# Hybrid trunk layer with gated convolutions, memory attention and normalised output projection

A Trainium2 kernel in Tile, and a series of changes to it. Each change is traced through the code, then its result is given.

The kernel transposes the input tokens into `hh` and `hl`, a high and a low half per block of 128 model channels, and TensorE projects them block by block in three passes that accumulate in PSUM. The first `NHEAD` blocks start on columns that are not yet normalised: `take` multiplies their results by the token factors in `rrow`, and `rescale` later normalises the stored columns. ScalarE and VectorE evacuate each PSUM bank into gates, convolution inputs, queries and gated outputs, most of them tiles of one tag with `NBIG` slots. Side work such as weight splits, attention and layer norm sits in the queue `steps`, popped twice per pass by `side()`, while the convolution taps are issued by `run_taps` after each projection. The framework derives semaphores and slot releases from the order in which the code traces reads and writes.

## The inputs

The reference program's inputs, by name, type and shape:

~~~text
x_prompt: float32 [1, 1024, 1024]
x_sample: float32 [8, 8, 1024]
state_conv_a: float32 [1, 8, 2, 384]
state_conv_b: float32 [1, 8, 30, 384]
cache_mem_k: float32 [1, 8, 256, 4, 64]
cache_mem_v: float32 [1, 8, 256, 4, 64]
mem_prompt: float32 [1, 256, 1024]
g_norm: float32 [1, 1024]
w_in: float32 [1, 1024, 3200]
w_conv_a: float32 [1, 3, 384]
b_conv_a: float32 [1, 384]
w_conv_b: float32 [1, 31, 384]
b_conv_b: float32 [1, 384]
ln_g: float32 [1, 384]
ln_b: float32 [1, 384]
w_out: float32 [1, 1024, 1024]
g_mem: float32 [1, 1024]
w_mem_k: float32 [1, 1024, 256]
w_mem_v: float32 [1, 1024, 256]
g_final: float32 [1024]
~~~

## The kernel

This version passes the check below. Parts that the changes do not touch are left out, as marked.

~~~python
from collections import deque
from contextlib import ExitStack
import concourse.bass as bass
import concourse.tile as tile
from concourse import mybir
from concourse._compat import with_exitstack
from concourse.masks import make_identity
F32 = mybir.dt.float32
F32R = mybir.dt.float32r
AF = mybir.ActivationFunctionType
ALU = mybir.AluOpType
AX = mybir.AxisListType
D = 1024
KT = 8
SEQ = 1024
NB = 8
NS = 64
NT = SEQ + NS
NMEM = 256
EPS = 1e-6
SCALE = 0.125
NBIG = 45
A0, A1, A2, A3, A4, A5 = 2, 9, 5, 3, 3, 1
S0, S1, S2, S3 = 4, 7, 6, 2
L0, L1, L2 = 1, 3, 2
T1, T2, T3 = 2, 2, 3
TAPPRI = 100
WARM = 8
HEAD = [(0, 256), (256, 384), (640, 448)]
REST = [(0, 384), (384, 384), (768, 320)]
NHEAD = 4
RAW = 640
@with_exitstack
def hybrid_trunk_kernel(
    ctx: ExitStack,
    tc: tile.TileContext,
    x_prompt, x_sample, state_conv_a, state_conv_b, cache_mem_k, cache_mem_v, mem_prompt,
    g_norm, w_in, w_conv_a, b_conv_a, w_conv_b, b_conv_b, ln_g, ln_b, w_out, g_mem,
    w_mem_k, w_mem_v, g_final,
    y_prompt, y_sample, nca_p, ncb_p, nmk, nmv, nca_s, ncb_s,
):
    nc = tc.nc
    S, G, T = nc.scalar, nc.gpsimd, nc.tensor
    last_v = [None]
    class Vector:
        def __getattr__(self, op):
            f = getattr(nc.vector, op)
            def call(*a, **k):
                r = f(*a, **k)
                last_v[0] = r.ins
                return r
            return call
    V = Vector()
    cst = ctx.enter_context(tc.tile_pool(name="cst", bufs=1))
    sml = ctx.enter_context(tc.tile_pool(name="sml", bufs=3))
    big = ctx.enter_context(tc.tile_pool(name="big", bufs=NBIG))
    mmp = ctx.enter_context(tc.tile_pool(name="mmp", bufs=4, space=bass.MemoryType.PSUM))
    sdp = ctx.enter_context(tc.tile_pool(name="sdp", bufs=4, space=bass.MemoryType.PSUM))
    uid = [0]
    def nm(s):
        uid[0] += 1
        return f"{s}_{uid[0]}"
    def B(s, dt=F32, cols=NT):
        return big.tile([128, cols], dt, tag="b", name=nm(s))
    def SD():
        return sdp.tile([128, 512], F32, tag="s", name=nm("sd"))
    def MM():
        return mmp.tile([128, 512], F32, tag="m", name=nm("mm"))
    def SM(s, cols):
        return sml.tile([128, cols], F32, tag=f"{s}{cols}", name=nm(s))
    pe_t, dve_t = [0.0], [0.0]
    steps, taps = deque(), deque()
    def mm(out, lhsT, rhs, start, stop, cost):
        T.matmul(out, lhsT, rhs, start=start, stop=stop)
        pe_t[0] += cost
    def mm3(out, lhs, rhs, n, first, last):
        mm(out, lhs[0], rhs[0], first, last, max(n / 2.4, 107))
    def tr(out, in_, n):
        T.transpose(out, in_, ident[:n, :n])
        pe_t[0] += 107
    def dv(ns):
        dve_t[0] += ns
    def run_taps(n):
        if not taps:
            return
        anchor = last_v[0]
        with tc.issue_after(anchor), tc.high_priority(offset=-TAPPRI):
            for _ in range(min(n, len(taps))):
                taps.popleft()()
    def taps_per(n):
        return 3 if n < NHEAD else T1 if n < 11 else T2 if n < 13 else T3
    def side():
        if steps:
            f = steps.popleft()
            if f is not None:
                f()
    def mk(f, *a):
        return lambda: f(*a)
    def flush_steps():
        while steps:
            side()
    epst = cst.tile([128, 1], F32, name="epst")
    warm = cst.tile([128, 1], F32, name="warm")
    ident = cst.tile([128, 128], F32, name="ident")
    identr = cst.tile([128, 128], F32R, name="identr")
    graw = cst.tile([8, 128], F32, name="graw")
    gT = cst.tile([128, 16], F32, name="gT")
    prm = [cst.tile([128, 54], F32, name=f"prm{j}") for j in range(3)]
    u_s = [cst.tile([128, 334], F32, name=f"us{j}") for j in range(3)]
    s_s = [cst.tile([128, 82], F32, name=f"ss{j}") for j in range(3)]
    qblk = cst.tile([128, 2, NB, 32], F32, name="qblk")
    gf = [None]
    def rstd_chain(ss, n, mean_n, rows=128):
        y = SM("y", n)
        S.activation(y[:rows], ss, AF.Sqrt, bias=epst[:rows], scale=1.0 / mean_n)
        v = SM("v", n)
        V.tensor_scalar(v[:rows], ss, 1.0 / mean_n, EPS, ALU.mult, ALU.add)
        y0 = SM("y0", n)
        V.reciprocal(y0[:rows], y[:rows])
        t = SM("t", n)
        V.tensor_tensor(t[:rows], y0[:rows], v[:rows], ALU.mult)
        t2 = SM("t2", n)
        V.tensor_tensor(t2[:rows], t[:rows], y0[:rows], ALU.mult)
        t3 = SM("t3", n)
        V.tensor_scalar(t3[:rows], t2[:rows], -0.5, 1.5, ALU.mult, ALU.add)
        dv(800)
        return y0, t3
    hh = [None] * KT
    hl = [None] * KT
    xt = [None] * 9
    xrows = [128] * 8 + [64]
    xcols = [i * 128 for i in range(9)]
    groups = [[0, 1], [2, 3, 4], [5, 6, 7, 8]]
    def x_src(i):
        return x_prompt[0, i * 128:(i + 1) * 128, :] if i < 8 else x_sample.rearrange("b t d -> (b t) d")
    def x_load(i):
        xt[i] = xt[i] or B("x", cols=D)
        if xrows[i] < 128:
            G.memset(xt[i][xrows[i]:], 0.0)
        nc.sync.dma_start(xt[i][:xrows[i]], x_src(i))
    class Norm:
        def __init__(self, ts, rows):
            self.ts, self.rows, self.n = ts, rows, len(ts)
            self.ss = SM("ss", self.n)
            if min(rows) < 128:
                G.memset(self.ss, 1.0)
        def square(self, i):
            r = self.rows[i]
            junk = B("junk", cols=D)
            S.activation(junk[:r], self.ts[i][:r], AF.Square, accum_out=self.ss[:r, i:i + 1])
        def square_v(self, i):
            junk = B("junk", cols=D)
            V.tensor_tensor_reduce(
                junk, self.ts[i], self.ts[i], 1.0, 0.0, ALU.mult, ALU.add, self.ss[:, i:i + 1]
            )
            dv(1130)
        def chain(self):
            self.y0, self.t3 = rstd_chain(self.ss, self.n, D)
        def factor(self):
            self.f = SM("f", self.n)
            V.tensor_tensor(self.f, self.y0, self.t3, ALU.mult)
        def scale_act(self, i):
            r, t = self.rows[i], self.ts[i]
            S.activation(t[:r], t[:r], AF.Copy, scale=self.f[:r, i:i + 1])
        def scale(self, i, eng=None):
            r, t = self.rows[i], self.ts[i]
            (eng or V).tensor_scalar(t[:r], t[:r], self.y0[:r, i:i + 1], self.t3[:r, i:i + 1], ALU.mult, ALU.mult)
            if eng is None:
                dv(660)
    def x_half(i, h, q):
        if h == 0:
            xt[i] = B("x", cols=D)
        q.dma_start(xt[i][:, h * 512:h * 512 + 512], x_src(i)[:, h * 512:h * 512 + 512])
    def rescale(k):
        a, b = hh[k][:, :RAW], hl[k][:, :RAW]
        t = B("t", cols=RAW)
        V.tensor_tensor(t, a.bitcast(F32), b.bitcast(F32), ALU.add)
        V.tensor_tensor(t, t, rrow[0], ALU.mult)
        S.copy(a, t)
        V.tensor_sub(b, t, a.bitcast(F32))
        dv(1900)
    def gm_T():
        ps = SD()
        T.transpose(ps[:, 0:8], graw, ident[:8, :8])
        V.tensor_copy(gT[:, 8:16], ps[:, 0:8])
    def x_T(c, k):
        x_ev(c, k, x_tr(c, k))
    def x_tr(c, k):
        off, n = HEAD[c]
        ps = SD()
        for i in groups[c]:
            o = xcols[i] - off
            tr(ps[:, o:o + 128], xt[i][:, k * 128:(k + 1) * 128], 128)
        return ps
    def x_ev(c, k, ps):
        x_ev_hi(c, k, ps)
        x_ev_lo(c, k, ps)
    def x_ev_hi(c, k, ps):
        off, n = HEAD[c]
        S.activation(hh[k][:, off:off + n], ps[:, :n], AF.Copy, scale=gT[:, k:k + 1])
    def x_ev_lo(c, k, ps):
        off, n = HEAD[c]
        V.scalar_tensor_tensor(
            hl[k][:, off:off + n], ps[:, :n], gT[:, k:k + 1],
            hh[k][:, off:off + n].bitcast(F32), ALU.mult, ALU.subtract,
        )
        dv(n / 0.96 + 130)
# ... lines 208 to 216 left out
    NCT = len(order)
    raw, whi, wlo = {}, {}, {}
    hrw, hwh, hwl = [None] * 4, [None] * 4, [None] * 4
    def hsl(k):
        return slice((k % 2) * 512, (k % 2) * 512 + 512)
    def hw_load(k, q=nc.sync):
        if k % 2 == 0:
            hrw[k // 2] = B("wr", cols=D)
        c0 = order[0][2] * 128
        q.dma_start(hrw[k // 2][:, hsl(k)], w_in[0, k * 128:(k + 1) * 128, c0:c0 + 512])
    def hw_hi(k, copy):
        if k % 2 == 0:
            hwh[k // 2] = B("wh", F32R, D)
            hwl[k // 2] = B("wl", F32R, D)
        c0 = (k % 2) * 512
        for a in (range(c0, c0 + 512, 256) if k == 0 else ()):
            copy(hwh[0][:, a:a + 256], hrw[0][:, a:a + 256])
        if k:
            copy(hwh[k // 2][:, hsl(k)], hrw[k // 2][:, hsl(k)])
    def hw_lo(k):
        V.tensor_sub(hwl[k // 2][:, hsl(k)], hrw[k // 2][:, hsl(k)], hwh[k // 2][:, hsl(k)].bitcast(F32))
        dv(602)
    def w_block(n, k, lo):
        if n < NHEAD:
            o = (k % 2) * 512 + n * 128
            return (hwl if lo else hwh)[k // 2][:, o:o + 128]
        return (wlo if lo else whi)[n][:, k * 128:(k + 1) * 128]
    def w_load(n):
        if n >= NCT:
            return
        c0 = order[n][2] * 128
        raw[n] = B("wr", cols=D)
        nc.sync.dma_start(
            raw[n].rearrange("p (k c) -> p k c", k=KT),
            w_in[0, :, c0:c0 + 128].rearrange("(k p) c -> p k c", p=128),
        )
    def split(dst_hi, dst_lo, src, a, b):
        S.copy(dst_hi[:, a:b], src[:, a:b])
        V.tensor_sub(dst_lo[:, a:b], src[:, a:b], dst_hi[:, a:b].bitcast(F32))
        dv((b - a) / 0.96 + 69)
    def w_hi(n, copy):
        whi[n] = B("wh", F32R, D)
        wlo[n] = B("wl", F32R, D)
        for a in (0, 512):
            copy(whi[n][:, a:a + 512], raw[n][:, a:a + 512])
    def w_lo(n):
        for a in (0, 512):
            V.tensor_sub(wlo[n][:, a:a + 512], raw[n][:, a:a + 512], whi[n][:, a:a + 512].bitcast(F32))
            dv(602)
    def w_split(n, half):
        if n >= NCT:
            return
        if half == 0:
            whi[n] = B("wh", F32R, D)
            wlo[n] = B("wl", F32R, D)
        split(whi[n], wlo[n], raw[n], half * 512, half * 512 + 512)
# ... lines 273 to 275 left out
    def tb(ap):
        return ap.rearrange("p (b t) -> p t b", b=NB)
    def queue_taps(j):
        w = prm[j][:, W31:W31 + 31]
        def tap(k):
            if k == 0:
                accB[j] = B("accB")
            acc = accB[j][:, :SEQ]
            src = u_p[j][:, k:k + SEQ]
            if k == 0:
                V.tensor_scalar(acc, src, w[:, 0:1], prm[j][:, BB:BB + 1], ALU.mult, ALU.add)
            else:
                V.scalar_tensor_tensor(acc, src, w[:, k:k + 1], acc, ALU.mult, ALU.add)
            dv(1200)
        reds = []
        def products(k0, nk):
            pr = B("prod", cols=D)
            p3 = pr[:, :nk * NS].rearrange("p (k i) -> p k i", i=NS)
            for k in range(nk):
                src = u_s[j][:, (k0 + k) * NB:(k0 + k) * NB + NS]
                S.activation(p3[:, k, :], src, AF.Copy, scale=w[:, k0 + k:k0 + k + 1])
            r = sml.tile([128, NS], F32, tag="red", name=nm("red"), bufs=2)
            V.reduce_sum(r, pr[:, :nk * NS].rearrange("p (k i) -> p i k", i=NS), axis=AX.X)
            dv(1000)
            reds.append(r)
        def total():
            V.scalar_tensor_tensor(
                tb(accB[j][:, SEQ:]), reds[0].rearrange("p (t b) -> p t b", b=NB), prm[j][:, BB:BB + 1],
                reds[1].rearrange("p (t b) -> p t b", b=NB), ALU.add, ALU.add,
            )
            dv(200)
        for k in range(31):
            taps.append(mk(tap, k))
            if k == 10:
                taps.append(mk(products, 0, 16))
            if k == 20:
                taps.append(mk(products, 16, 15))
        taps.append(total)
    sig = [None] * 3
    s_p = [None] * 3
    cgt = [None]
    tA = [None] * 3
    Q = [None] * 4
    aO = [None] * 2
    mh, ml = [None] * KT, [None] * KT
    ms = [None]
    def chunks(n):
        return HEAD if n < NHEAD else REST
    def pieces(ch):
        off, n = ch
        np_ = min(off + n, SEQ) - off
        return off, n, np_, n - np_
    rawc, rrow = [False], [None]
    def take(dst, ps, off, n):
        if rawc[0]:
            V.tensor_tensor(dst, ps[:, :n], rrow[0][:, off:off + n], ALU.mult)
            dv(n / 0.96 + 70)
        else:
            S.copy(dst, ps[:, :n])
    def us_new(j):
        return u_s[j][:, 240:304].rearrange("p (t b) -> p t b", b=NB)
    def ev_a(c, ps, j):
        off, n, p, s = pieces(c)
        if c[0] == 0:
            u_p[j] = B("u")
            G.memset(u_p[j][:, 0:30], 0.0)
        take(u_p[j][:, 30 + off:30 + off + p], ps, off, p)
        if s:
            S.copy(us_new(j), tb(ps[:, p:n]))
    def ev_g(c, ps, j):
# ... lines 346 to 348 left out
        if j == 0:
            take(sig[j][:, off:off + n], ps, off, n)
            if s:
                S.activation(sig[0], sig[0], AF.Sigmoid)
                V.tensor_tensor(u_p[0][:, 30:30 + SEQ], u_p[0][:, 30:30 + SEQ], sig[0][:, :SEQ], ALU.mult)
                dv(1140)
        else:
            S.activation(sig[j][:, off:off + n], ps[:, :n], AF.Sigmoid)
            u = u_p[j][:, 30 + off:30 + off + p]
# ... lines 358 to 364 left out
    def ev_q(c, ps, j):
# ... lines 366 to 368 left out
                Q[2 * j + i] = B("Q", F32R, SEQ)
        qs = [(Q[2 * j + i], slice(64 * i, 64 * i + 64), slice(64 - 64 * i, 128 - 64 * i)) for i in range(2)]
        for i, (q, a, b) in enumerate(qs):
            S.copy(q[a, off:off + p], ps[a, :p])
            if s:
                h = 2 * j + i
                S.copy(qblk[a, j, :, h * 8:h * 8 + 8], ps[a, p:n].rearrange("p (b t) -> p b t", b=NB))
        for q, a, b in qs:
            V.tensor_sub(q[b, off:off + p], ps[a, :p], q[a, off:off + p].bitcast(F32))
            dv(p / 0.96 + 70)
    def ev_cg(c, ps, j):
        off, n, _, _ = pieces(c)
        if cgt[0] is None or (c[0] == 0 and j):
            cgt[0] = B("cg")
        take(cgt[0][:, off:off + n], ps, off, n)
    def ev_v(c, ps, j):
        off, n, p, s = pieces(c)
        if c[0] == 0:
            s_p[j] = B("s")
            G.memset(s_p[j][:, 0:2], 0.0)
        V.tensor_tensor(s_p[j][:, 2 + off:2 + off + p], ps[:, :p], cgt[0][:, off:off + p], ALU.mult)
        dv(p / 0.96 + 70)
        if s:
            V.tensor_tensor(
                s_s[j][:, 16:80].rearrange("p (t b) -> p t b", b=NB),
                tb(ps[:, p:n]), tb(cgt[0][:, SEQ:NT]), ALU.mult,
            )
            V.tensor_copy(s_s[j][:, 80:82], s_p[j][:, SEQ:SEQ + 2])
            conv_a(j)
    def conv_a(j):
        if True:
# ... lines 400 to 403 left out
            def ssl(k):
                return s_s[j][:, k * NB:k * NB + NS].rearrange("p (t b) -> p t b", b=NB)
            V.tensor_scalar(o, s_p[j][:, 0:SEQ], ws[0], b, ALU.mult, ALU.add)
            V.tensor_scalar(os_, ssl(0), ws[0], b, ALU.mult, ALU.add)
            for k in (1, 2):
                V.scalar_tensor_tensor(o, s_p[j][:, k:k + SEQ], ws[k], o, ALU.mult, ALU.add)
                V.scalar_tensor_tensor(os_, ssl(k), ws[k], os_, ALU.mult, ALU.add)
            dv(4000)
    def ev_bg(c, ps, j):
        off, n, _, _ = pieces(c)
        V.tensor_tensor(tA[j][:, off:off + n], ps[:, :n], tA[j][:, off:off + n], ALU.mult)
        dv(n / 0.96 + 70)
# ... lines 416 to 434 left out
    def evac(n, c, ps):
        kind, j, _ = order[n]
        c = chunks(n)[c]
        rawc[0] = n < NHEAD and c[0] < RAW
        if kind == "zA":
            ev_z(c, ps, j, tA[j])
        elif kind == "zB":
            ev_z(c, ps, 3 + j, accB[j])
        elif kind == "zX":
            ev_z(c, ps, 6 + j, aO[j])
        else:
            {"g": ev_g, "a": ev_a, "q": ev_q, "cg": ev_cg, "v": ev_v, "bg": ev_bg}[kind](c, ps, j)
    def pass_k(n, c, ps, p, k, last=2):
        off, N = chunks(n)[c]
        h = hl if p == 2 else hh
        mm(
            ps[:, :N], w_block(n, k, p == 1), h[k][:, off:off + N],
            p == 0 and k == 0, p == last and k == KT - 1, N / 2.4,
        )
    def pass_(n, c, ps, p):
        for k in range(KT):
            pass_k(n, c, ps, p, k)
            if k in (3, 7):
                side()
    def proj(n, c):
        ps = MM()
        for p in range(3):
            pass_(n, c, ps, p)
        evac(n, c, ps)
        run_taps(taps_per(n))
    stb = [None] * 2
    prw = [None]
    def load_params():
# ... lines 468 to 481 left out
        G.memset(qblk, 0.0)
    def params_T(j):
        ps = SD()
        cs = slice(j * 128, j * 128 + 128)
# ... lines 486 to 504 left out
    KH, KL = [None], [None]
    def mem_load():
        for i in range(2):
            mt[i] = B("mem", cols=D)
            nc.sync.dma_start(mt[i], mem_prompt[0, i * 128:(i + 1) * 128, :])
    def mem_norm():
        n = Norm(mt, [128, 128])
        for i in range(2):
            n.square(i)
        n.chain()
        for i in range(2):
            n.scale(i)
# ... lines 517 to 533 left out
    def wm_load(q):
        wm["r", q] = B("wmr", cols=D)
        r = wm["r", q].rearrange("p (a c) -> p a c", a=2)
        nc.sync.dma_start(r[:, :, 0:256], w_mem_k[0, q * 256:q * 256 + 256, :].rearrange("(a p) c -> p a c", p=128))
        nc.sync.dma_start(r[:, :, 256:512], w_mem_v[0, q * 256:q * 256 + 256, :].rearrange("(a p) c -> p a c", p=128))
    def wm_split(q, half):
        if half == 0:
            wm["h", q] = B("wmh", F32R, D)
            wm["l", q] = B("wml", F32R, D)
        split(wm["h", q], wm["l", q], wm["r", q], half * 512, half * 512 + 512)
    kvps = [None] * 2
    def kv_mm(q, i):
        if q == 0:
            kvps[i] = SD()
        for a in range(2):
            k = 2 * q + a
            for wk, hk in (("h", "h"), ("l", "h"), ("h", "l")):
                mm(
                    kvps[i], mT[f"{hk}{k // 4}"][:, (k % 4) * 256 + i * 128:(k % 4) * 256 + i * 128 + 128],
                    wm[wk, q][:, a * 512:a * 512 + 512],
                    k == 0 and wk == "h" and hk == "h", k == KT - 1 and hk == "l", 216,
                )
    def kv_ev(i):
# ... lines 557 to 567 left out
        nc.sync.dma_start(nmv[0, 0, i * 128:i * 128 + 128].rearrange("m h d -> m (h d)"), kv[0][:, i * 512 + 256:i * 512 + 512])
    def k_T(hp):
        if hp == 0:
            KH[0] = B("KH", F32R, D)
            KL[0] = B("KL", F32R, D)
        ps = SD()
        for a in range(2):
            for i in range(2):
                h = 2 * hp + a
                tr(ps[:, a * 256 + i * 128:a * 256 + i * 128 + 128], kvv[0][:, i * 512 + h * 128:i * 512 + h * 128 + 128], 128)
        sl = slice(hp * 512, hp * 512 + 512)
        S.copy(KH[0][:, sl], ps)
        V.tensor_sub(KL[0][:, sl], ps, KH[0][:, sl].bitcast(F32))
        dv(600)
    P_, PT, mx_, sm_ = {}, {}, {}, {}
    def at_scores(i):
        if i == 0:
            for p in range(2):
                aO[p] = B("aO")
        tk = slice(i * 128, i * 128 + 128)
        P_[i] = B("P", cols=D)
        mx = SM("mx", 4)
        nb = SM("nb", 4)
        sm_[i] = SM("sm", 4)
        bank = []
        for hp in range(2):
            ps = SD()
            bank.append(ps)
            for a in range(2):
                h = 2 * hp + a
                for n, kk in enumerate((KH[0], KL[0])):
                    mm(ps[:, a * 256:a * 256 + 256], Q[h][:, tk], kk[:, h * 256:h * 256 + 256], n == 0, n == 1, 109)
            V.reduce_max(mx[:, 2 * hp:2 * hp + 2], ps.rearrange("p (a b) -> p a b", a=2), axis=AX.X)
        V.tensor_scalar(nb, mx, -SCALE, None, ALU.mult)
        dv(1300)
        for h in range(4):
            S.activation(
                P_[i][:, h * 256:h * 256 + 256], bank[h // 2][:, (h % 2) * 256:(h % 2) * 256 + 256],
                AF.Exp, bias=nb[:, h:h + 1], scale=SCALE, accum_out=sm_[i][:, h:h + 1],
            )
    def at_norm(i):
        rc = SM("rc", 4)
        V.reciprocal(rc, sm_[i])
        dv(100)
        for h in range(4):
            p = P_[i][:, h * 256:h * 256 + 256]
            S.activation(p, p, AF.Copy, scale=rc[:, h:h + 1])
    def at_T(i):
        PT[i] = B("PT", cols=D)
        for q in range(2):
            ps = SD()
            for a in range(4):
                c = (q * 4 + a) * 128
                tr(ps[:, a * 128:a * 128 + 128], P_[i][:, c:c + 128], 128)
            S.copy(PT[i][:, q * 512:q * 512 + 512], ps)
    def at_pv(i):
        banks = [SD(), SD()]
        for hp in range(2):
            for t in range(4):
                for m in range(2):
                    for a in range(2):
                        h = 2 * hp + a
                        mm(
                            banks[hp][a * 64:a * 64 + 64, t * 128:t * 128 + 128],
                            kv[0][:, m * 512 + 256 + h * 64:m * 512 + 256 + h * 64 + 64],
                            PT[i + t][:, (h * 2 + m) * 128:(h * 2 + m) * 128 + 128],
                            m == 0, m == 1, 57,
                        )
        for hp in range(2):
            S.copy(aO[hp][:, i * 128:i * 128 + 512], banks[hp])
    kc, vc, KTs, Os, Pts = {}, {}, {}, {}, {}
    def c_load(g, p):
        b0 = g * 4 + 2 * p
        for d, src in ((kc, cache_mem_k), (vc, cache_mem_v)):
            d[g, p] = B("cache", cols=D)
            for i in range(2):
                nc.sync.dma_start(
                    d[g, p][:, i * 512:i * 512 + 512].rearrange("p (m c) -> p m c", m=2),
                    src[0, b0 + i].rearrange("(m p) h d -> p m (h d)", p=128),
                )
    def sa_T(g, bp, p):
        if bp == 0:
            KTs[g, p] = B("KTs", cols=D)
        ps = SD()
        for i in range(2):
            for m in range(2):
                c = (i * 2 + m)
                tr(ps[:, c * 128:c * 128 + 128], kc[g, bp][:, c * 256 + p * 128:c * 256 + p * 128 + 128], 128)
        o = KTs[g, p][:, bp * 512:bp * 512 + 512]
        S.copy(o, ps)
    def sa_scores():
        banks = [SD(), SD()]
        for g in range(2):
            for p in range(2):
                for b in range(4):
                    mm(
                        banks[g][b * 32:b * 32 + 32, 0:256], qblk[:, p, g * 4 + b, :],
                        KTs[g, p][:, b * 256:b * 256 + 256], p == 0, p == 1, 55,
                    )
        for g in range(2):
            ps = banks[g]
            mx, nb = SM("mx", 1), SM("nb", 1)
            P_["s", g] = B("Ps", cols=256)
            sm_["s", g] = SM("sm", 1)
            V.reduce_max(mx, ps[:, 0:256], axis=AX.X)
            V.tensor_scalar(nb, mx, -SCALE, None, ALU.mult)
            S.activation(P_["s", g], ps[:, 0:256], AF.Exp, bias=nb, scale=SCALE, accum_out=sm_["s", g])
            dv(500)
    def sa_norm(g):
        rc = SM("rc", 1)
        V.reciprocal(rc, sm_["s", g])
        V.tensor_scalar(P_["s", g], P_["s", g], rc, None, ALU.mult)
        dv(400)
    def sa_pT(g):
        ps = SD()
        for m in range(2):
            tr(ps[:, m * 128:m * 128 + 128], P_["s", g][:, m * 128:m * 128 + 128], 128)
        Pts[g] = B("Pts", cols=256)
        V.tensor_copy(Pts[g], ps[:, 0:256])
        dv(330)
# ... lines 688 to 752 left out
    def ln_mean():
        lst["nmu"] = SM("lnnmu", 9)
        V.tensor_scalar(lst["nmu"], lst["sum"], -1.0 / 384, None, ALU.mult)
        dv(100)
    def ln_sq(i):
        t = lnx[i // 2][:, (i % 2) * 384:(i % 2) * 384 + 384]
        junk = SD()
        S.activation(junk[:, :384], t, AF.Square, bias=lst["nmu"][:, i:i + 1], accum_out=lst["sq"][:, i:i + 1])
    def ln_rstd():
        y0, t3 = rstd_chain(lst["sq"], 9, 384)
        lst["r"] = SM("lnr", 9)
        V.tensor_tensor(lst["r"], y0, t3, ALU.mult)
    def ln_scale(i):
        t = lnx[i // 2][:, (i % 2) * 384:(i % 2) * 384 + 384]
        V.tensor_scalar(t, t, lst["nmu"][:, i:i + 1], lst["r"][:, i:i + 1], ALU.add, ALU.mult)
        dv(330)
    def ln_out(j, g):
        ps = SD()
        for n, i in enumerate(((0, 1, 2, 3), (4, 5, 6, 7), (8,))[g]):
            o = (i % 2) * 384 + j * 128
            tr(ps[:, n * 128:n * 128 + 128], lnx[i // 2][:, o:o + 128], 128)
        src = ps if g < 2 else ps[:, 64:128]
        n = 512 if g < 2 else NS
        S.activation(
            accB[j][:, g * 512:g * 512 + n], src, AF.Silu,
            bias=prm[j][:, LB:LB + 1], scale=prm[j][:, LG:LG + 1],
        )
    worder = [0, 1, 2, 6, 7, 3, 4, 5]
    wo_r, wo_h, wo_l = {}, {}, {}
    def wo_load(k):
        wo_r[k] = B("wor", cols=D)
        nc.sync.dma_start(wo_r[k], w_out[0, k * 128:(k + 1) * 128, :])
    def wo_split(k, half):
        if half == 0:
            wo_h[k] = B("woh", F32R, D)
            wo_l[k] = B("wol", F32R, D)
        split(wo_h[k], wo_l[k], wo_r[k], half * 512, half * 512 + 512)
# ... lines 790 to 823 left out
    def out_mm(bank, i, n, k, cs, last):
        w = cs.stop - cs.start
        a, b = mh[k][:, i * 128:i * 128 + 128], ml[k][:, i * 128:i * 128 + 128]
        mm(bank[:, :w], a, wo_h[k][:, cs], n == 0, False, w / 2.4)
        mm(bank[:, :w], b, wo_h[k][:, cs], False, False, w / 2.4)
        mm(bank[:, :w], a, wo_l[k][:, cs], False, last, w / 2.4)
    def out_last(i):
# ... lines 831 to 838 left out
        for f, cs in enumerate(parts):
# ... lines 840 to 847 left out
            if f < 2:
                V.tensor_tensor(res, bank[:, :w], res, ALU.add)
            junk = SD()
            S.activation(junk[:, :w], res, AF.Square, accum_out=ss[:, f:f + 1])
            if f == 1:
                V.tensor_tensor(pre, ss[:, 0:1], ss[:, 1:2], ALU.add)
                V.tensor_scalar(pre, pre, 1.0 / D, EPS, ALU.mult, ALU.add)
            V.scalar_tensor_tensor(yg[:, cs], res, -0.5, gf[0][:, cs], ALU.mult, ALU.mult)
        y, v, y0, t, r = (SM(n, 1) for n in ("y", "v", "y0", "t", "t3"))
        S.activation(y, ss[:, 2:3], AF.Sqrt, bias=pre, scale=1.0 / D)
        V.scalar_tensor_tensor(v, ss[:, 2:3], 1.0 / D, pre, ALU.mult, ALU.add)
        V.reciprocal(y0, y)
        V.scalar_tensor_tensor(t, y0, v, y0, ALU.mult, ALU.mult)
        V.scalar_tensor_tensor(r, t, -3.0, y0, ALU.add, ALU.mult)
        dst = y_prompt[0, i * 128:i * 128 + 128]
        for cs in (slice(0, 320), slice(320, 640)):
            V.tensor_scalar(yg[:, cs], yg[:, cs], r, None, ALU.mult)
            nc.sync.dma_start(dst[:, cs], yg[:, cs])
        cs = slice(640, 1024)
        S.activation(yg[:, cs], yg[:, cs], AF.Copy, scale=r)
        nc.scalar.dma_start(dst[:, cs], yg[:, cs])
    xres = {}
    def xres_load(i):
        xres[i] = B("xres", cols=D)
        nc.sync.dma_start(xres[i][:xrows[i]], x_src(i))
    def startup():
        V.memset(epst, EPS)
        make_identity(nc, ident)
        x_half(0, 0, nc.sync)
        nc.scalar.dma_start(graw, g_norm[0].rearrange("(k p) -> k p", p=128))
# ... lines 878 to 886 left out
        x_load(2)
        for k in (6, 7):
            hw_load(k)
        for i in range(3, 8):
            x_load(i)
        for k in range(KT):
            hh[k] = B("hh", F32R)
            hl[k] = B("hl", F32R)
        wps = MM()
        for _ in range(WARM):
            T.matmul(wps[:, :128], ident, ident, start=True, stop=True)
        xt[8] = B("x", cols=D)
        n0, n1, n2 = (Norm([xt[i] for i in g], [xrows[i] for i in g]) for g in groups)
        rrow[0] = B("rrow", cols=RAW)
        fb = B("fb", cols=RAW)
        def r_bc(norm, off):
            norm.chain()
            norm.factor()
            for i in range(norm.n):
                o = off + i * 128
                V.tensor_scalar(fb[:, o:o + 128], ident, 0.0, norm.f[:, i:i + 1], ALU.mult, ALU.add)
            dv(500)
        def r_tr(c):
            ps = SD()
            off, n = HEAD[c]
            for o in range(0, n, 128):
                tr(ps[:, o:o + 128], fb[:, off + o:off + o + 128], 128)
            return ps
        banks = [SD() for _ in range(4)]
        def x0_tr(k, i):
            tr(banks[k][:, i * 128:i * 128 + 128], xt[i][:, k * 128:(k + 1) * 128], 128)
        T.transpose(wps[:, 256:264], graw, ident[:8, :8])
        V.tensor_copy(gT[:, 0:8], wps[:, 256:264])
        for k in range(3):
            for i in (0, 1):
                x0_tr(k, i)
        acc = [MM() for _ in range(NHEAD)]
        def p(k, j):
            for n in range(NHEAD):
                pass_k(n, 0, acc[n], j, k, 1)
        def hi(k):
            x_ev_hi(0, k, banks[k])
        def lo(k):
            x_ev_lo(0, k, banks[k])
        def late(k):
            banks.append(SD())
            for i in (0, 1):
                x0_tr(k, i)
# ... lines 935 to 959 left out
        nc.sync.dma_start(graw, g_mem[0].rearrange("(k p) -> k p", p=128))
        w_load(NHEAD)
        late(4)
        late(5)
# ... lines 964 to 982 left out
        p(3, 1)
        n0.square(0)
        hw_hi(5, S.copy)
        hw_lo(5)
        p(4, 0)
        n0.square(1)
        p(4, 2)
        p(4, 1)
# ... lines 991 to 993 left out
        hw_hi(7, S.copy)
        r_bc(n0, 0)
        hw_lo(7)
        p(5, 2)
        p(5, 1)
        t1 = [x_tr(1, 0), x_tr(1, 1)]
        p(6, 0)
        x_ev(1, 0, t1[0])
        x_ev(1, 1, t1[1])
        p(6, 2)
        p(6, 1)
        rps = r_tr(0)
        S.copy(rrow[0][:, :256], rps[:, :256])
        t1.append(x_tr(1, 2))
        x_ev_hi(1, 2, t1[2])
        for n in range(NHEAD):
            for j in (0, 2, 1):
                pass_k(n, 0, acc[n], j, KT - 1, 1)
            if n == 0:
                t1.append(x_tr(1, 3))
                x_ev_hi(1, 3, t1[3])
                n1.square(0)
            evac(n, 0, acc[n])
        x_ev_lo(1, 2, t1[2])
        x_ev_lo(1, 3, t1[3])
        acc = [MM() for _ in range(NHEAD)]
        for k in range(KT):
            if k > 3:
                x_ev(1, k, t1[k])
            for n in range(NHEAD):
                pass_k(n, 1, acc[n], 0, k)
            if k + 4 < KT:
                t1.append(x_tr(1, k + 4))
            if k in (4, 5):
                n1.square(k - 3)
        r_bc(n1, 256)
        for i in range(4):
            n2.square(i)
        n2.chain()
        n2.factor()
        n2.scale_act(0)
        n2.scale(1)
        n2.scale_act(2)
        n2.scale(3)
        for n in range(NHEAD):
            pass_(n, 1, acc[n], 1)
        rps = r_tr(1)
        V.tensor_copy(rrow[0][:, 256:RAW], rps[:, :RAW - 256])
        steps.extend([None, None])
        for k in range(KT):
            steps.append(mk(x_T, 2, k))
        for n in range(NHEAD):
            pass_(n, 1, acc[n], 2)
            evac(n, 1, acc[n])
        flush_steps()
    if True:
        with tc.manual_schedule():
            startup()
        steps.append(mk(params_T, 0))
        for k in range(KT):
            steps += [mk(rescale, k)] + [None] * (k % 2)
        w_load(NHEAD + 1)
        for h in range(2):
            steps.append(mk(w_split, NHEAD, h))
        steps.append(mem_norm)
        for j in (1, 2):
            steps += [mk(params_T, j), None]
        steps.append(gm_T)
        for n in (0, 3, 1, 2):
            proj(n, 2)
        flush_steps()
        for n in range(NHEAD, NCT):
            w_load(n + 2)
            kind, j, _ = order[n]
            if n == NHEAD:
                for q in range(2):
                    wm_load(q)
                for k in range(4):
                    steps += [mk(mem_T, k), None, None]
                for q in range(4):
                    for h in range(2):
                        steps += [mk(wm_split, q, h), None]
                    steps += [None] * 4
                    for i in range(2):
                        steps += [mk(kv_mm, q, i), None, None]
                    if q < 2:
                        steps.append(mk(wm_load, q + 2))
                steps += [mk(kv_ev, 0), mk(kv_ev, 1)] + [None] * 6 + [mk(k_T, 0), mk(k_T, 1)]
            if n == 10:
                flush_steps()
            if n == 11:
                c_load(0, 0)
                NO = [None]
                steps += NO * A0
                steps += [mk(at_scores, 0)] + NO * A1 + [mk(at_norm, 0)] + NO * A2
                for i in range(8):
                    nxt = i < 7
                    steps += ([mk(at_scores, i + 1)] if nxt else []) + NO * A3
                    steps += [mk(at_T, i)] + NO * A4
                    steps += ([mk(at_norm, i + 1)] if nxt else []) + ([mk(at_pv, i - 3)] if i % 4 == 3 else []) + NO * A5
            if n == 12:
                c_load(0, 1)
            if n == 13:
                c_load(1, 0)
            if n == 14:
                c_load(1, 1)
                for g in range(2):
                    for bp in range(2):
                        for p in range(2):
                            steps.append(mk(sa_T, g, bp, p))
                            steps.append(None)
                steps.append(sa_scores)
                steps += [None] * S0
                for g in range(2):
                    steps.append(mk(sa_norm, g))
                steps += [None] * S1
                for g in range(2):
                    steps.append(mk(sa_pT, g))
                steps += [None] * S2
                steps.append(sa_pv)
                steps += [None] * S3
                for g in range(2):
                    steps.append(mk(sa_out, g))
            if n == 17:
                ms[0] = B("ms", F32R, D)
                steps.append(st_out)
            if n == 19:
                run_taps(1000)
                for i in range(9):
                    steps += [mk(ln_in, i), None]
                steps += [ln_mean, None]
                for i in range(9):
                    steps += [mk(ln_sq, i)]
                steps += [None] * L0 + [ln_rstd] + [None] * L1
                for g in range(3):
                    for i in ((0, 1, 2, 3), (4, 5, 6, 7), (8,))[g]:
                        steps.append(mk(ln_scale, i))
                    for j in range(3):
                        steps += [None] * L2 + [mk(ln_out, j, g)]
            if n == 22:
                flush_steps()
                gf[0] = B("gf", cols=D)
                nc.sync.dma_start(gf[0], g_final.partition_broadcast(128))
                wo_load(worder[0])
                wo_load(worder[1])
                xres_load(0)
            if n == 23:
                for k in (0, 1):
                    steps += [None, mk(wo_split, worder[k], 0), None, mk(wo_split, worder[k], 1)]
                wo_load(worder[2])
            for i, c in enumerate((2, 0, 1) if n == NHEAD else (0, 1, 2)):
                proj(n, c)
                if i < 2:
                    w_split(n + 1, i)
        flush_steps()
        def hook(n):
            for m in ((2, 3) if n == 0 else (n + 3,)):
                if m < KT:
                    if worder[m] not in wo_r:
                        wo_load(worder[m])
                    wo_split(worder[m], 0)
                    wo_split(worder[m], 1)
        for m in range(3, 6):
            wo_load(worder[m])
        xres_load(1)
        seq = [0, 8, 1, 2, 3, 4, 5, 6, 7]
        xres_load(8)
        for n, i in enumerate(seq):
            if n + 2 < 9 and seq[n + 2] not in xres:
                xres_load(seq[n + 2])
            if n == 8:
                out_last(i)
            else:
                out_tile(i, hook if n == 0 else None)
_INS = [
    "x_prompt", "x_sample", "state_conv_a", "state_conv_b", "cache_mem_k", "cache_mem_v", "mem_prompt",
# ... lines 1170 to 1172 left out
_OUTS = [
# ... lines 1174 to 1177 left out
def kernel(**inputs):
# ... lines 1179 to 1185 left out
    for name in _INS:
        a = _np.ascontiguousarray(inputs[name])
        arrays[f"in_{name}_dram"] = a
        args.append(nc.dram_tensor(f"in_{name}_dram", a.shape, _mybir.dt.from_np(a.dtype), kind="ExternalInput").ap())
    for i, (shape, dtype) in enumerate(_OUTS):
        dt = _mybir.dt.from_np(_np.dtype(dtype))
        args.append(nc.dram_tensor(f"out_{i}_dram", shape, dt, kind="ExternalOutput").ap())
# ... lines 1193 to 1197 left out
~~~

## The check

Each version is built for the chip and then run in the instruction-level simulator with its race detector on. The run must end, and the outputs must be finite and agree with the reference within bounds. A version can fail by a data race (a PSUM bank conflict among them), a semaphore race, a deadlock, NaN or inf, wrong values, a read of memory that it has not written, or a refusal by the build. The simulator fills memory that was never written with NaN and refuses most reads of bytes that still belong to an earlier tile. Tile gives a tile its slot at its first write; tiles of one tag take their slots in the order in which the code first writes them, while other ready work may be reordered; a deadlock over slots is found when the kernel is built.

## Change 1, to the kernel above

~~~diff
--- before.py
+++ after.py
@@ -26,10 +26,10 @@
 T1, T2, T3 = 2, 2, 3
 TAPPRI = 100
 WARM = 8
-HEAD = [(0, 256), (256, 384), (640, 448)]
+HEAD = [(0, 256), (256, 256), (512, 256), (768, 320)]
 REST = [(0, 384), (384, 384), (768, 320)]
 NHEAD = 4
-RAW = 640
+RAW = 512
 @with_exitstack
 def hybrid_trunk_kernel(
     ctx: ExitStack,
@@ -130,7 +130,7 @@
     xt = [None] * 9
     xrows = [128] * 8 + [64]
     xcols = [i * 128 for i in range(9)]
-    groups = [[0, 1], [2, 3, 4], [5, 6, 7, 8]]
+    groups = [[0, 1], [2, 3], [4, 5], [6, 7, 8]]
     def x_src(i):
         return x_prompt[0, i * 128:(i + 1) * 128, :] if i < 8 else x_sample.rearrange("b t d -> (b t) d")
     def x_load(i):
@@ -175,7 +175,7 @@
         a, b = hh[k][:, :RAW], hl[k][:, :RAW]
         t = B("t", cols=RAW)
         V.tensor_tensor(t, a.bitcast(F32), b.bitcast(F32), ALU.add)
-        V.tensor_tensor(t, t, rrow[0], ALU.mult)
+        V.tensor_tensor(t, t, rrow[0][:, RAW:], ALU.mult)
         S.copy(a, t)
         V.tensor_sub(b, t, a.bitcast(F32))
         dv(1900)
@@ -328,7 +328,7 @@
     rawc, rrow = [False], [None]
     def take(dst, ps, off, n):
         if rawc[0]:
-            V.tensor_tensor(dst, ps[:, :n], rrow[0][:, off:off + n], ALU.mult)
+            V.tensor_tensor(dst, ps[:, :n], rrow[0][:, RAW + off:RAW + off + n], ALU.mult)
             dv(n / 0.96 + 70)
         else:
             S.copy(dst, ps[:, :n])
@@ -378,7 +378,7 @@
             dv(p / 0.96 + 70)
     def ev_cg(c, ps, j):
         off, n, _, _ = pieces(c)
-        if cgt[0] is None or (c[0] == 0 and j):
+        if c[0] == 0:
             cgt[0] = B("cg")
         take(cgt[0][:, off:off + n], ps, off, n)
     def ev_v(c, ps, j):
@@ -896,21 +896,20 @@
         for _ in range(WARM):
             T.matmul(wps[:, :128], ident, ident, start=True, stop=True)
         xt[8] = B("x", cols=D)
-        n0, n1, n2 = (Norm([xt[i] for i in g], [xrows[i] for i in g]) for g in groups)
-        rrow[0] = B("rrow", cols=RAW)
-        fb = B("fb", cols=RAW)
+        n0, n1, n2, n3 = (Norm([xt[i] for i in g], [xrows[i] for i in g]) for g in groups)
+        rrow[0] = B("rrow", cols=2 * RAW)
         def r_bc(norm, off):
             norm.chain()
             norm.factor()
-            for i in range(norm.n):
+            for i in (0, 1):
                 o = off + i * 128
-                V.tensor_scalar(fb[:, o:o + 128], ident, 0.0, norm.f[:, i:i + 1], ALU.mult, ALU.add)
+                V.tensor_scalar(rrow[0][:, o:o + 128], ident, 0.0, norm.f[:, i:i + 1], ALU.mult, ALU.add)
             dv(500)
-        def r_tr(c):
+        def r_tr(off):
             ps = SD()
-            off, n = HEAD[c]
-            for o in range(0, n, 128):
-                tr(ps[:, o:o + 128], fb[:, off + o:off + o + 128], 128)
+            for i in (0, 1):
+                o = off + i * 128
+                tr(ps[:, i * 128:i * 128 + 128], rrow[0][:, o:o + 128], 128)
             return ps
         banks = [SD() for _ in range(4)]
         def x0_tr(k, i):
@@ -1003,7 +1002,7 @@
         p(6, 2)
         p(6, 1)
         rps = r_tr(0)
-        S.copy(rrow[0][:, :256], rps[:, :256])
+        S.copy(rrow[0][:, RAW:RAW + 256], rps[:, :256])
         t1.append(x_tr(1, 2))
         x_ev_hi(1, 2, t1[2])
         for n in range(NHEAD):
@@ -1024,21 +1023,22 @@
                 pass_k(n, 1, acc[n], 0, k)
             if k + 4 < KT:
                 t1.append(x_tr(1, k + 4))
-            if k in (4, 5):
-                n1.square(k - 3)
+            if k == 4:
+                n1.square(1)
         r_bc(n1, 256)
-        for i in range(4):
-            n2.square(i)
+        n2.square(0)
+        n2.square(1)
         n2.chain()
+        n3.square(0)
         n2.factor()
         n2.scale_act(0)
         n2.scale(1)
-        n2.scale_act(2)
-        n2.scale(3)
+        n3.square(1)
+        n3.square(2)
         for n in range(NHEAD):
             pass_(n, 1, acc[n], 1)
-        rps = r_tr(1)
-        V.tensor_copy(rrow[0][:, 256:RAW], rps[:, :RAW - 256])
+        rps = r_tr(256)
+        V.tensor_copy(rrow[0][:, RAW + 256:], rps[:, :256])
         steps.extend([None, None])
         for k in range(KT):
             steps.append(mk(x_T, 2, k))
@@ -1046,21 +1046,28 @@
             pass_(n, 1, acc[n], 2)
             evac(n, 1, acc[n])
         flush_steps()
+        n3.chain()
+        n3.scale(0)
+        n3.scale(1)
+        n3.scale(2)
     if True:
         with tc.manual_schedule():
             startup()
-        steps.append(mk(params_T, 0))
         for k in range(KT):
-            steps += [mk(rescale, k)] + [None] * (k % 2)
+            steps.append(mk(x_T, 3, k))
+        for k in range(KT):
+            steps += [mk(rescale, k), None]
+        for n in range(NHEAD):
+            proj(n, 2)
         w_load(NHEAD + 1)
         for h in range(2):
             steps.append(mk(w_split, NHEAD, h))
         steps.append(mem_norm)
-        for j in (1, 2):
+        for j in range(3):
             steps += [mk(params_T, j), None]
         steps.append(gm_T)
         for n in (0, 3, 1, 2):
-            proj(n, 2)
+            proj(n, 3)
         flush_steps()
         for n in range(NHEAD, NCT):
             w_load(n + 2)
@@ -1141,10 +1148,10 @@
                 for k in (0, 1):
                     steps += [None, mk(wo_split, worder[k], 0), None, mk(wo_split, worder[k], 1)]
                 wo_load(worder[2])
-            for i, c in enumerate((2, 0, 1) if n == NHEAD else (0, 1, 2)):
+            for c in range(3):
                 proj(n, c)
-                if i < 2:
-                    w_split(n + 1, i)
+                if c < 2:
+                    w_split(n + 1, c)
         flush_steps()
         def hook(n):
             for m in ((2, 3) if n == 0 else (n + 3,)):
~~~

The change recuts the head into four column chunks, sets `RAW` to 512, folds `fb` into a wider `rrow`, and reorders the following steps and projections. Two things are to be checked: whether `take` and `rescale` read only the columns of `rrow[0]` that receive the `r_tr` results, and whether every `x_T(3, k)` and `rescale` is traced before a pass outside `startup` reads the `hh` and `hl` columns it writes.

`r_bc` fills columns 0:512 of `rrow[0]` with factors that are constant along a row, and `r_tr` transposes them so that each column holds its token's factor. `S.copy` stores the first result in columns 512:768 before `evac(n, 0, acc[n])`, and `V.tensor_copy` stores the second in 768:1024 before `evac(n, 1, acc[n])`. `rawc[0]` is true only for chunks starting at 0 and 256, so `take` reads exactly those two ranges. `rescale` reads `rrow[0][:, RAW:]`, 512 columns against the 512 of `a` and `b`.

After `startup`, `steps` holds eight `x_T(3, k)` and eight pairs of `rescale` and `None`, 24 entries. Each `proj` pops 6, and four `proj(n, 2)` calls pop all 24. Those projections read columns 512:768, which the `x_T(2, k)` steps have filled by the end of the `flush_steps()` inside `startup`.

`proj(n, 3)`, reading 768:1088, and the blocks from `NHEAD` on are traced after that. `n3.scale` normalises `xt[6]` to `xt[8]` ahead of every `x_T(3, k)`, so each of these readers finds its finished columns. `params_T(0)` is now the fourth entry behind the 24 and is popped in the first `proj(n, 3)` before its `evac`; in the head `s` is nonzero only in that last chunk, so neither the gating of `u_p[0]` in `ev_g` nor a `conv_a` call comes earlier.

Verdict: it passes the check.

Result: the version passed the check.

## Change 2, on top of change 1

~~~diff
--- before.py
+++ after.py
@@ -328,7 +328,7 @@
     rawc, rrow = [False], [None]
     def take(dst, ps, off, n):
         if rawc[0]:
-            V.tensor_tensor(dst, ps[:, :n], rrow[0][:, RAW + off:RAW + off + n], ALU.mult)
+            V.tensor_tensor(dst, ps[:, :n], rrow[0][:, off:off + n], ALU.mult)
             dv(n / 0.96 + 70)
         else:
             S.copy(dst, ps[:, :n])
@@ -378,7 +378,7 @@
             dv(p / 0.96 + 70)
     def ev_cg(c, ps, j):
         off, n, _, _ = pieces(c)
-        if c[0] == 0:
+        if cgt[0] is None or (c[0] == 0 and j):
             cgt[0] = B("cg")
         take(cgt[0][:, off:off + n], ps, off, n)
     def ev_v(c, ps, j):
~~~

The change makes `take` index `rrow[0]` from `off` instead of `RAW + off`, and restores the earlier condition for allocating `cgt[0]` in `ev_cg`. Two things are to be checked: whether `ev_cg` gives `cgt[0]` a fresh tile at the first chunk evacuated for each `j`, and whether columns `off:off + n` of `rrow[0]` hold the row-broadcast norm factors when `take` multiplies by them.

Chunks are evacuated in column order: `startup` calls `evac(n, 0, acc[n])` and then `evac(n, 1, acc[n])`, and the loop from `NHEAD` on uses `for c in range(3)`. The chunk with `c[0] == 0` therefore comes first in every block. A nonzero `j` allocates there, and with `j` of 0 the clause `cgt[0] is None` allocates there. Later chunks keep the tile, so this place holds.

`r_bc` writes columns 0:512 of `rrow[0]` as `ident` times 0.0 plus `norm.f[:, i:i + 1]`. Partition p of all 128 columns then carries the factor of token p. Only the transposed copies in 512:1024 carry one factor per column. The Trainium skill's TensorE page gives a matmul as `lhsT.T @ rhs`, so `ps` has channels on partitions and tokens on columns.

For offsets 0 and 256 `take` now reads columns 0:256 and 256:512. These are written, so nothing is NaN, but within each block of 128 tokens, channel p of every token is scaled by the factor of that block's token p. `rescale` still reads `RAW:`, so later blocks are right, while the head blocks feed wrong values for tokens 0 to 511 into `y_prompt`.

Verdict: it gives wrong values.

Result: the version gave wrong values.

~~~text
output 0 (1, 1024, 1024): relative error 2.159e-02 (under 2e-2 is asked for); farthest at (0, 261, 597): 32.69694900512695 for 28.608123779296875
output 1 (8, 8, 1024): relative error 9.533e-07 (under 2e-2 is asked for); farthest at (5, 7, 179): -75.92181396484375 for -75.92193603515625
output 2 (1, 1, 2, 384): relative error 8.944e-07 (under 2e-2 is asked for); farthest at (0, 0, 0, 264): -2.285026788711548 for -2.2850327491760254
output 3 (1, 1, 30, 384): relative error 6.992e-07 (under 2e-2 is asked for); farthest at (0, 0, 24, 131): 2.372188091278076 for 2.3721911907196045
output 4 (1, 1, 256, 4, 64): relative error 6.306e-07 (under 2e-2 is asked for); farthest at (0, 0, 119, 2, 49): 72.84892272949219 for 72.84877014160156
[cut]
~~~

## Change 3, to the kernel above

This one passes the check and is taken as given; a later change starts from it.

~~~diff
--- before.py
+++ after.py
@@ -620,21 +620,21 @@
                 c = (q * 4 + a) * 128
                 tr(ps[:, a * 128:a * 128 + 128], P_[i][:, c:c + 128], 128)
             S.copy(PT[i][:, q * 512:q * 512 + 512], ps)
-    def at_pv(i):
-        banks = [SD(), SD()]
+    def at_pv():
         for hp in range(2):
-            for t in range(4):
+            banks = [SD(), SD()]
+            for i in range(8):
                 for m in range(2):
                     for a in range(2):
                         h = 2 * hp + a
                         mm(
-                            banks[hp][a * 64:a * 64 + 64, t * 128:t * 128 + 128],
+                            banks[i // 4][a * 64:a * 64 + 64, (i % 4) * 128:(i % 4) * 128 + 128],
                             kv[0][:, m * 512 + 256 + h * 64:m * 512 + 256 + h * 64 + 64],
-                            PT[i + t][:, (h * 2 + m) * 128:(h * 2 + m) * 128 + 128],
+                            PT[i][:, (h * 2 + m) * 128:(h * 2 + m) * 128 + 128],
                             m == 0, m == 1, 57,
                         )
-        for hp in range(2):
-            S.copy(aO[hp][:, i * 128:i * 128 + 512], banks[hp])
+            for j in range(2):
+                S.copy(aO[hp][:, j * 512:j * 512 + 512], banks[j])
     kc, vc, KTs, Os, Pts = {}, {}, {}, {}, {}
     def c_load(g, p):
         b0 = g * 4 + 2 * p
@@ -1082,7 +1082,6 @@
             if n == 10:
                 flush_steps()
             if n == 11:
-                c_load(0, 0)
                 NO = [None]
                 steps += NO * A0
                 steps += [mk(at_scores, 0)] + NO * A1 + [mk(at_norm, 0)] + NO * A2
@@ -1090,12 +1089,12 @@
                     nxt = i < 7
                     steps += ([mk(at_scores, i + 1)] if nxt else []) + NO * A3
                     steps += [mk(at_T, i)] + NO * A4
-                    steps += ([mk(at_norm, i + 1)] if nxt else []) + ([mk(at_pv, i - 3)] if i % 4 == 3 else []) + NO * A5
-            if n == 12:
+                    steps += ([mk(at_norm, i + 1)] if nxt else []) + ([at_pv] if i == 7 else []) + NO * A5
+            if n == 14:
+                c_load(0, 0)
                 c_load(0, 1)
-            if n == 13:
+            if n == 15:
                 c_load(1, 0)
-            if n == 14:
                 c_load(1, 1)
                 for g in range(2):
                     for bp in range(2):
~~~

## Change 4, to the kernel above

This one passes the check and is taken as given; a later change starts from it.

~~~diff
--- before.py
+++ after.py
@@ -1056,7 +1056,7 @@
         for h in range(2):
             steps.append(mk(w_split, NHEAD, h))
         steps.append(mem_norm)
-        for j in (1, 2):
+        for j in range(3):
             steps += [mk(params_T, j), None]
         steps.append(gm_T)
         for n in (0, 3, 1, 2):
~~~

## Change 5, on top of change 4

~~~diff
--- before.py
+++ after.py
@@ -1049,9 +1049,8 @@
     if True:
         with tc.manual_schedule():
             startup()
-        steps.append(mk(params_T, 0))
         for k in range(KT):
-            steps += [mk(rescale, k)] + [None] * (k % 2)
+            steps += [mk(rescale, k), None]
         w_load(NHEAD + 1)
         for h in range(2):
             steps.append(mk(w_split, NHEAD, h))
~~~

The change drops the leading `params_T(0)` step, leaving the one in the later loop, and follows every `rescale` step with a `None`. Two things are to be checked: whether `params_T(0)` writes `prm[0]` before any tap issued by `run_taps` reads it, and whether every `rescale(k)` is traced before the blocks from `NHEAD` on read the first `RAW` columns of `hh` and `hl`.

`steps` now begins with eight pairs of `rescale` and `None`, 16 entries, then two `w_split` entries and `mem_norm`; `params_T(0)` is entry 20. One `proj` pops 6 entries, because `pass_` calls `side()` at `k in (3, 7)` in three passes. It then calls `evac` and `run_taps(taps_per(n))`, three taps for `n < NHEAD`.

The blocks go `(0, 3, 1, 2)`, so the four `run_taps` calls stand after 6, 12, 18 and 24 pops. `order` and the call of `queue_taps` are among the left-out lines; with `ev_g` for `j == 0` as block 3, directly behind block 0, `u_p[0]` is gated on the chunk with `s` and row 0's taps start from that finished row after 12 pops. `tap(0)` reads `w[:, 0:1]` and `prm[0][:, BB:BB + 1]` while entry 20 is still queued. A read traced ahead of a write is not ordered behind it, so the tap reads `prm[0]` before it is filled.

`rescale(7)` is entry 15, popped in the third projection, and `flush_steps()` precedes the loop from `NHEAD`. That place holds, and the run stops at `prm[0]`.

Verdict: it reads memory that it has not written, or goes out of bounds.

Result: the version read memory that it had not written, or went out of bounds.

~~~text
RuntimeError: Attempt to read data for sbuf tensor prm0_76 (id: 12) accessed memory that's uninitialized
~~~

## Change 6, on top of change 3

~~~diff
--- before.py
+++ after.py
@@ -1082,6 +1082,7 @@
             if n == 10:
                 flush_steps()
             if n == 11:
+                c_load(0, 0)
                 NO = [None]
                 steps += NO * A0
                 steps += [mk(at_scores, 0)] + NO * A1 + [mk(at_norm, 0)] + NO * A2
~~~

The change adds a `c_load(0, 0)` call at `n == 11` while keeping the one at `n == 14`, so `kc[0, 0]` and `vc[0, 0]` are allocated and loaded twice. Two things are to be checked: whether the slots of the first pair become free for later tiles of tag `b` without a deadlock, and whether `sa_T` and `sa_pv` read fully loaded tiles under those keys.

The call at `n == 11` makes two tiles through `d[g, p] = B("cache", cols=D)`, each written by two `nc.sync.dma_start` calls that read only kernel inputs. At `n == 14` the second call rebinds `kc[0, 0]` and `vc[0, 0]`, and the steps that look them up are queued only at `n == 15`. The first pair thus has its four loads as its only accessors, and its slots are released when those land. In the version it starts from, the tile next in first-write order gets a slot that is free or that earlier tiles release. The extra tiles take that slot in turn and hand it back without needing any later tile, so no circle can close.

`sa_T` evaluates `kc[g, bp]` when `side()` calls it, after the rebinding, and `sa_pv` is queued behind it. The second pair's loads for `i` of 0 and 1 each write 512 columns, 1024 in all. `sa_T` reads up to `c * 256 + p * 128 + 128`, which is 1024 for `c` of 3 and `p` of 1. Those loads are traced before the reads, so the reads wait for them and see complete tiles.

Verdict: it passes the check.

Result: the version passed the check.
